# A change to a kernel

A Trainium2 kernel in raw Bass. Each change is traced through the code before it is run; then its result is given, and at the end why.

## The inputs

From the reference program:

~~~python
D_MODEL = 1024
BATCH = 1
SEQ = 2048
DEPTH = 1
DEC_BATCH = 8
DEC_SEQ = 4
PAST_LEN = 8192
PAGE_SIZE = 128
HEAD_DIM = 64
MIX_WIDTH = D_MODEL
ATTN_SCALE = HEAD_DIM ** -0.5
H_A = MIX_WIDTH // 4 // HEAD_DIM
HKV_A = H_A // 2
WIN_A = 128
H_C = MIX_WIDTH // 4 // HEAD_DIM
HKV_C = H_C
C_BRANCHES = ((128, 1), (512, 4), (2048, 16))
WIN_C_MAX = 2048
D_INNER_B = MIX_WIDTH // 2
SSM_HEAD_DIM = 64
H_B = D_INNER_B // SSM_HEAD_DIM
SSM_GROUPS = 2
D_STATE = 128
CONV_K = 4
CONV_DIM = D_INNER_B + 2 * SSM_GROUPS * D_STATE
SSD_CHUNK = 128
D_FF = 4 * D_MODEL
NUM_BUCKETS = 32
REL_MAX_DIST = 2048
BLOCK = 128
EPS = 1e-6
IN_SPLITS = (H_A * HEAD_DIM, HKV_A * HEAD_DIM, HKV_A * HEAD_DIM,
             H_C * HEAD_DIM, HKV_C * HEAD_DIM, HKV_C * HEAD_DIM,
             D_INNER_B, CONV_DIM, H_B)
IN_COLS = sum(IN_SPLITS)
kernel_name = "hymba_swa_ssd_dilated_decoder_step"
~~~

The reference program's inputs, by name, type and shape:

~~~text
x_prompt: float32 [1, 2048, 1024]
x_sample: float32 [8, 4, 1024]
cache_a_k: float32 [1, 8, 128, 2, 64]
cache_a_v: float32 [1, 8, 128, 2, 64]
cache_c_k: float32 [1, 8, 2048, 4, 64]
cache_c_v: float32 [1, 8, 2048, 4, 64]
state_ssm: float32 [1, 8, 8, 64, 128]
state_conv: float32 [1, 8, 3, 1024]
norm_mix_g: float32 [1, 1024]
w_in: float32 [1, 1024, 2824]
a_q_norm_g: float32 [1, 64]
a_k_norm_g: float32 [1, 64]
a_sinks: float32 [1, 4]
c_q_norm_g: float32 [1, 64]
c_k_norm_g: float32 [1, 64]
rel_bias: float32 [32, 8]
conv_w: float32 [1, 4, 1024]
conv_b: float32 [1, 1024]
dt_bias: float32 [1, 8]
a_log: float32 [1, 8]
d_skip: float32 [1, 8]
ssm_norm_g: float32 [1, 512]
w_out: float32 [1, 1024, 1024]
norm_mlp_g: float32 [1, 1024]
w_up: float32 [1, 1024, 4096]
w_down: float32 [1, 4096, 1024]
~~~

## The kernel

This version passes the check below. Parts that the changes do not touch are left out, as marked.

~~~python
from contextlib import ExitStack
import collections
import itertools
import math
import numpy as np
import concourse.bass as bass
from concourse import mybir
from concourse.alu_op_type import AluOpType as ALU
ACT = mybir.ActivationFunctionType
AX = mybir.AxisListType
F32 = mybir.dt.float32
F16 = mybir.dt.float16
# ... lines 13 to 37 left out
    def __init__(self, nc, ctx, stage, before=None):
        self.nc, self.ctx, self.stage, self.before = nc, ctx, stage, before
# ... lines 40 to 66 left out
def tokens(nc, io, before):
    with ExitStack() as ctx:
# ... lines 69 to 198 left out
        def claim(key, bank, sem, n):
            if bank in last_use:
                need[key] = last_use[bank]
            last_use[bank] = (sem, n)
        def take_bank(key, sem):
# ... lines 204 to 207 left out
            claim(key, bank, sem, counts[sem.name])
        for kind, n, j, q in units:
# ... lines 210 to 222 left out
            elif kind == "ahead":
                free_banks = [i for i in range(NPROD - 1, -1, -1) if prod[i] is not order["col", 11][0]]
                ahead_bank[j] = free_banks[j]
                claim(("ahead", j), ahead_bank[j], None, 0)
        def free(eng, *key):
# ... lines 228 to 253 left out
        with nc.Block() as block:
# ... lines 255 to 624 left out
            def _(pe):
# ... lines 626 to 650 left out
                def pair(k):
                    pe.wait_ge(ul_ready, turn_no[0, k] + 1)
                    pe.wait_ge(wl_ready, k + 1)
                    for t in range(2):
                        for q in range(3):
                            if k == 0:
                                free(pe, "prod", 0, t, q)
# ... lines 658 to 660 left out
                def one(n, j, q):
                    free(pe, "prod", n, j, q)
# ... lines 663 to 667 left out
                def z(c):
                    free(pe, "col", c)
# ... lines 670 to 676 left out
                for kind, n, j, q in units:
                    if kind == "line":
                        if j == 0:
                            pe.wait_ge(hot_in, 32)
                        free(pe, "line", j)
# ... lines 682 to 701 left out
                    elif kind == "ahead":
                        free(pe, "ahead", j)
# ... lines 704 to 726 left out
NDENSE, NSPARSE = 2, 6
def core(nc, io, before):
    with ExitStack() as ctx:
# ... lines 730 to 759 left out
        piece = a.sb("piece", [P, 10 * P])
# ... lines 761 to 770 left out
        dense = [a.ps(f"dense{i}", [P, 512]) for i in range(NDENSE)]
        spare = [a.ps(f"spare{i}", [P, 512]) for i in range(NSPARSE)]
# ... lines 773 to 835 left out
        pnt = a.sb("pnt", [NS, 2, 2, P], F16)
        so = a.sb("so", [P, 4, NS])
        so_hi = a.sb("so_hi", [P, 4, NS], F16)
        so_lo = a.sb("so_lo", [P, 4, NS], F16)
        s_top = a.sb("s_top", [P, 2])
        s_den = a.sb("s_den", [P, 4])
        s_rden = a.sb("s_rden", [P, 2])
        s_es = a.sb("s_es", [P, 1])
        s_sink = a.sb("s_sink", [P, 1])
        KC = 9
        b_old = piece[:, 0:512].rearrange("p (k c) -> p k c", c=P)
        b_new = piece[:, 512:528].rearrange("p (k t) -> p k t", t=DEC_T)
        masks = piece[:, 528:592].rearrange("p (k t) -> p k t", t=NS)
        sc = soft[:, 0:640].rearrange("p (k c) -> p k c", c=P + NS)
        b_all = soft[:, 640:768].rearrange("p (k t) -> p k t", t=NS)
        pn = soft[:, 768:832].rearrange("p (k t) -> p k t", t=NS)
        smp_in, piece_in, smp_out, smp_done, smp_taken, smp_turned, smp_copied, smp_step = (
            a.sem("smp_in"), a.sem("piece_in"), a.sem("smp_out"), a.sem("smp_done"), a.sem("smp_taken"), a.sem("smp_turned"), a.sem("smp_copied"), a.sem("smp_step"))
        TURN_Q, SUM_N, TURN_S, TURN_P, SUM_V = 1, 2, 3, 4, 5
        piece_hi, piece_lo = a.sem("piece_hi"), a.sem("piece_lo")
        COPY_Q, EXPS, COPY_P, COPY_O = 1, 6, 7, 8
        KEPT_V, LOW_Q, BIASED, SCORED, TOPPED, SCALED, LOW_P, ADDED, LOW_O = 2, 3, 4, 5, 8, 13, 14, 15, 16
        arrived = list(itertools.accumulate([16 * (4, 2)[i % 2] for i in range(16)] + [16 * (2, 1)[i % 2] for i in range(16)]))
        N_RAW = 72
        js = a.sb("js", [P, 4, OROW])
        jt = a.sb("jt", [P, 2, 256])
        j_m = a.sb("j_m", [P, 4])
        j_e = a.sb("j_e", [P, 4, 4])
        j_w = a.sb("j_w", [P, 4, 4])
        j_den = a.sb("j_den", [P, 2, 4])
        j_f = a.sb("j_f", [P, 4, 4])
        j_hi = a.sb("j_hi", [P, 4, P], F16)
        j_lo = a.sb("j_lo", [P, 4, P], F16)
        js_in, j_step, j_exp, j_ready, j_turned, jh_ready, jl_ready, j_out = (
            a.sem(s) for s in ("js_in", "j_step", "j_exp", "j_ready", "j_turned", "jh_ready", "jl_ready", "j_out"))
        J_STEPS = 12
        held = [(staged[:, :, :].rearrange("p i c -> p (i c)"), 0, 5), (js[:, :, :].rearrange("p k c -> p (k c)")[:, 0:1024], 5, 2),
                (jt[:, :, :].rearrange("p k c -> p (k c)"), 7, 1)]
        state_s = [tile[:, 512 * k:512 * k + 512] for tile, _, many in held for k in range(many)]
        picked_s = [tile[0:NS, 4 * k:4 * k + 4, :].rearrange("p h t -> p (h t)") for tile in (dec, grown) for k in range(2)]
        ss_in, ss_pe, ss_act, ss_dve, ss_pool, ss_out = (a.sem(s) for s in ("ss_in", "ss_pe", "ss_act", "ss_dve", "ss_pool", "ss_out"))
        SX_PE, SB_PE, SCB_PE, SD_PE, SY_PE, SG_PE, SH_PE = 1, 2, 3, 4, 5, 7, (6, 8, 9, 10)
        SB_ACT, SGROWN, SDEC, SSQ, SLOG, SRMS, SHI = 1, 2, 3, 4, 5, 6, 7
        SX_DVE, SLOW, SSEG, SMIX, SSKIP, SM, SLO, SPICK, SADD = 1, 2, 3, 4, 5, 11, 14, (6, 7, 9, 12), (8, 10, 13, 15)
        SZERO, SC_POOL, SGATE, SFADE = 1, 2, 3, 3
        SS_ALL = 16 * 5
        yt_s = y[0:NS, :, :].rearrange("p k c -> p (k c)")
        pu_in, col_out = a.sems("pu_in", 2), a.sems("col_out", 2)
        col_done, col_taken, tap, conv_done, silu_done, conv_out, halo_set = (
            a.sem(s) for s in ("col_done", "col_taken", "tap", "conv_done", "silu_done", "conv_out", "halo_set"))
        mix_of = [io[s].rearrange("(k p) t -> p k t", p=P) for s in ("mix_hi", "mix_lo")]
        tiles_of = io["xc"].rearrange("(k p) t -> p k t", p=P)
        z_of = io["zs"].rearrange("(k p) t -> p k t", p=P)
        ssm_of = [io[s][256:768, :].rearrange("(k p) t -> p k t", p=P) for s in ("mix_hi", "mix_lo")]
        def start(b):
            return PIECES[b][0][0]
        def width(b):
            return sum(w for _, w in PIECES[b])
        def residual(b, i):
            n = (KT * b + i + KT) % NH
            return h[:, n, :] if n < KT else h_more[:, n - KT, :]
        def pieces(b):
            return [(i, s - start(b), w) for i, (s, w) in enumerate(PIECES[b])]
        def tiles_of_block(b):
            out = []
            for kind in (0, 1, 2) if b else (1, 2, 0):
                for t in range(4):
                    n, before_it, step = (4 * b + t) * P, (4 * b + t - 1) * P, 1
                    if kind == 2:
                        n, before_it, step = b * 512 + t, (b - 1) * 512 + t, 4
                    if before_it >= 0 and (t == 0 or kind == 2):
                        out.append((kind, before_it, step, False, False))
                    out.append((kind, n, step, True, before_it >= 0))
            return out
        att = [(3, i, 16, True, False) for i in range(16)]
        att_end = [len(att)]
        for b in range(NB):
            att += tiles_of_block(b)
            att_end.append(len(att))
        real_no = list(itertools.accumulate((int(t[3]) for t in att), initial=0))
# ... lines 916 to 921 stand in the diff
        def scan_parts(c):
            return [("scan", c, part, 0) for part in range(3)]
        def joins(b):
            out = []
            for t in range(4 * b, 4 * b + 4):
                out += [("weigh", t, 0, 0), ("turn", t, 0, 0)]
            return out
        def plan():
            beside = collections.defaultdict(list)
            at = 4 * COL_AHEAD + 1
            for slot in att_slots(0, att_end[0]):
                beside[at].append(slot)
                at += 3
            for n, slot in enumerate(att_slots(att_end[0], att_end[1])):
                beside[at].append(slot)
                at += 4 - n % 2
            for k in range(7):
                beside[38 + 3 * k].append(("sscan", k, 0, 0))
            for c in range(4):
                first, second, third = scan_parts(c)
                beside[at].insert(0, first)
                beside[at + 7].append(second)
                at += 11
                beside[at].append(third)
            for unit in joins(0):
                beside[at].append(unit)
                at += 6 if unit[0] == "weigh" else 0
            for n in range(4):
                for i in range(12):
                    for quarter in range(4):
                        yield "col", n, i, quarter
                        if quarter == 3 and i % 4 == 0 and (n or i):
                            yield "silu", n if i else n - 1, i // 4 - 1 if i else 2, 0
                        if n == 0 and i in (4, 7) and quarter == 0:
                            yield "dt", i // 7, 0, 0
                        yield from beside.pop(48 * n + 4 * i + quarter, [])
                        if n == 3 and quarter == 3 and i in (9, 10):
                            yield "ahead", i - 9, 0, 0
            yield "silu", 3, 2, 0
            for n in sorted(beside):
                yield from beside[n]
            for i in range(KT):
                yield "out", 0, i, 0
            yield "sum", 0, 0, 0
            for i in range(KT):
                yield "norm", 0, i, 0
            for b in range(NB):
                beside = iter(())
                if b + 1 < NB:
                    some = [[] for _ in range(HOST_FROM[b])] + [[s] for s in att_slots(att_end[b + 1], att_end[b + 2])]
                    for c in range(4 * b + 4, 4 * b + 8):
                        x1, x2, x3 = scan_parts(c)
                        some += [[x1], [], [x2], [x3]]
                    j = joins(b + 1)
                    some += [[j[0]], [], [j[1], j[2]], [], [j[3], j[4]], [], [j[5], j[6]], [], [j[7]]]
                    some += [[]] * (56 - len(some))
                    if b == 1:
                        some[1] = some[1] + [("sq", 0, 0, 0)]
                        for k in range(16):
                            some[3 + 3 * k] = some[3 + 3 * k] + [("split", k, 0, 0)]
                            some[5 + 3 * k] = [("sk", k // 2, k % 2, 0)] + some[5 + 3 * k]
                    if b == 2:
                        for k in range(3):
                            some[k + k // 2] = some[k + k // 2] + [("sx", k, 0, 0)]
                        for k in range(16):
                            some[12 + 2 * k] = some[12 + 2 * k] + [("split", 16 + k, 0, 0)]
                            some[13 + 2 * k] = some[13 + 2 * k] + [("sv", k // 2, k % 2, 0)]
                        some[45] = some[45] + [("se", 0, 0, 0)]
                    beside = iter(some)
                for q in range(4):
                    for f in range(HF):
                        yield "up", b, HF * q + f, 0
                        yield from next(beside, [])
                    for i in range(KT):
                        yield "down", b, KT * q + i, 0
                        if q < 3:
                            yield from next(beside, [])
                            continue
                        if i >= 1:
                            yield "y", b, i - 1, 0
                        if b + 1 < NB:
                            for j in OUT_AFTER[i]:
                                yield "out", b + 1, j, 0
                            if i == KT - 2:
                                yield "sum", b + 1, 0, 0
                                yield "norm", b + 1, 0, 0
                                yield "norm", b + 1, 1, 0
                assert not list(beside)
                if b + 1 < NB:
                    yield "norm", b + 1, 2, 0
                    yield "y", b, 7, 0
                    for i in range(3, KT):
                        yield "norm", b + 1, i, 0
            yield "tail", NB - 1, 0, 0
            yield "y", NB - 1, 7, 0
            yield "tail", NB - 1, 1, 0
        units = list(plan())
        slot_of, slot_at, slot_free = {}, [], []
        order, bank_of, need, last_use = {}, {}, {}, {}
        counts = collections.Counter()
        def sk_bank(n, j, s):
            return (0 if 5 + 3 * (2 * n + j) < att_end[2 + 1] - att_end[2] + 4 else 3) + s
        def claim(key, bank, sem, n):
            if bank in last_use:
                need.setdefault(key, []).append(last_use[bank])
            last_use[bank] = (sem, n)
        def col_no(n, i):
            return 12 * n + i + 1 - COL_AHEAD
        for i in range(COL_AHEAD):
            bank, bank_of["col", 0, i] = col_ahead[i]
            last_use[bank] = (col_taken, i + 1)
        for kind, b, i, k in units:
            if kind in ("out", "up", "down") or kind == "col" and k == 0 and col_no(b, i) > 0:
                slot_of[kind, b, i] = len(slot_at)
                slot_at.append((kind, b, i))
            if kind == "col" and k == 0 and col_no(b, i) > 0:
                bank = counts["dense"] % NDENSE
                bank_of["col", b, i] = dense[bank]
                counts["dense"] += 1
                claim(("col", b, i), f"dense{bank}", col_taken, 12 * b + i + 1)
                slot_free.append((col_done, col_no(b, i)))
            if kind in ("out", "sum", "up", "down", "y", "tail"):
                for q, _, _ in pieces(b) if kind in ("out", "sum", "up", "down") else [(0, 0, 0)]:
                    order[kind, b, i, q] = counts[kind]
                    counts[kind] += 1
                    if kind in ("y", "tail"):
                        counts["act" if i % 2 else "dve"] += 1
                        free = (y_act, counts["act"]) if i % 2 else (y_dve, counts["dve"])
                    else:
                        free = ({"out": out_added, "sum": total_log, "up": r_ready, "down": down_added}[kind], counts[kind])
                    if kind in ("y", "tail", "sum"):
# ... lines 1053 to 1058 stand in the diff
                        counts["dense"] += 1
                        claim((kind, b, i, q), f"dense{bank}", *free)
                if kind in ("out", "up", "down"):
                    slot_free.append(({"out": out_done, "up": up_done, "down": down_done}[kind], counts[kind]))
            elif kind == "dt" and b:
                claim(("dt",), 0, dt_act, 6)
            elif kind == "att":
                first, end = b, i
                for key, n in (("O", k - 3), ("P", k - 2), ("S", k - 1)):
                    if first <= n < end and att[n][3]:
                        e = real_no[n] + 1
                        if key == "O":
                            claim(("O", n), 5, o_ready, e)
                        elif key == "P":
                            claim(("P", n, 0), 3, lo_ready, 2 * e - 1)
                            claim(("P", n, 1), 4, lo_ready, 2 * e)
                        else:
                            claim(("S", n), 1, top, e)
                            claim(("S", n), 2, top, e)
            elif kind == "scan":
                c = b
                if i == 0:
                    claim(("X", c), 0, x_ready, c + 1)
                    claim(("B", c), 1, b_ready, c + 1)
                    claim(("CB", c), 2, low_ready, c + 1)
                elif i == 1:
                    claim(("Y", c), 5, skipped, c + 1)
                    claim(("H", c), 0, state_ready, c + 1)
                else:
                    claim(("G", c), 3, g_log, c + 1)
            elif kind == "turn":
                claim(("J", b), 2, jl_ready, b + 1)
            elif kind == "sscan":
                if b == 0:
                    claim(("SSX",), 0, ss_dve, SX_DVE)
                    claim(("SSB",), 1, ss_act, SB_ACT)
                    claim(("SSCB",), 2, ss_dve, SLOW)
                    claim(("SSD",), 5, ss_dve, SSEG)
                elif b == 1:
                    claim(("SSY",), 5, ss_dve, SSKIP)
                elif b >= 3:
                    claim(("SSH", b - 3), 0, ss_dve, SADD[b - 3])
                    claim(("SSH", b - 3), 5, ss_dve, SADD[b - 3])
                    if b == 3:
                        claim(("SSG",), 2, ss_act, SLOG)
            elif kind == "sq":
                claim(("SQ",), 5, smp_step, LOW_Q)
            elif kind == "sk":
                for s in range(2):
                    claim(("SK", b, i), sk_bank(b, i, s), smp_taken, 2 * b + i + 1)
            elif kind == "sx" and b == 0:
                for bank in (0, 1):
                    claim(("SN",), bank, smp_step, SCORED)
                claim(("SR",), 2, smp_step, SCORED)
            elif kind == "sx" and b == 2:
                claim(("SP",), 2, smp_step, LOW_P)
                claim(("SM",), 0, smp_step, LOW_P)
            elif kind == "sv":
                claim(("SV", b, i), 5, smp_taken, 16 + 2 * b + i + 1)
            elif kind == "se":
                claim(("SE",), 5, smp_step, ADDED)
        y_no = {(kind, b, i): n + 1 for n, (kind, b, i) in enumerate((kind, b, i) for kind, b, i, _ in units if kind in ("y", "tail"))}
        y_count = {(b, i): n for n, (b, i) in enumerate((b, i) for kind, b, i, _ in units if kind == "y")}
        def free(eng, *key):
            for sem, n in need.get(key, ()):
                eng.wait_ge(sem, n)
        raw_no = {q: n for n, q in enumerate(q for q in range(len(slot_at)) if slot_at[q][0] != "col" and slot_at[q][1] == 0)}
        def raw(q):
            return q in raw_no
        def home(q):
            kind, b, i = slot_at[q]
            return {"out": i, "up": 8 + i, "down": 40 + i, "col": 72 + (4 + i if i < 8 else i - 8)}[kind]
        def raw_src(q):
            kind, b, i = slot_at[q]
            if kind == "out":
                return io["w_out"][:, i * P:(i + 1) * P].rearrange("(k p) c -> p k c", p=P)
            if kind == "up":
                return io["w_up"][:, i * P:(i + 1) * P].rearrange("(k p) c -> p k c", p=P)
            rows, c = (i // KT) * HF * P, i % KT
            return io["w_down"][rows:rows + HF * P, c * P:(c + 1) * P].rearrange("(k p) c -> p k c", p=P)
# ... lines 1139 to 1154 left out
        with nc.Block() as block:
            @block.sync
            def _(sp):
# ... lines 1158 to 1188 left out
                def load_mix(b):
# ... lines 1190 to 1194 left out
                    sp.wait_ge(up_done, order["up", b - 1, 31, len(PIECES[b - 1]) - 1] + 1)
# ... lines 1196 to 1287 left out
                def load_stok():
                    sp.wait_ge(lo_split, N_RAW)
                    sp.dma_start(piece[0:NS, :], io["tok"][SEQ:TOK, 0:QKV]).then_inc(smp_in, 16)
                    sp.dma_start(s_sink[:, :], bass.AP(io["a_sinks"].tensor, 0, [[1, 4], [0, NS], [1, 1]]), allow_slow_non_contiguous=True).then_inc(smp_in, 16)
                def load_keys(n, j):
# ... lines 1293 to 1297 left out
                    for s in range(2):
                        rows = slice(HD * s, HD * s + HD)
                        sp.dma_start(piece[rows, 0:KC * P], io["c_kt"][n, :, 2 * j + s, :]).then_inc(piece_in, 16)
                        if j == 0:
                            sp.dma_start(piece[rows, KC * P:], io["a_kt"][n, :, s, :]).then_inc(piece_in, 16)
# ... lines 1303 to 1312 left out
                def load_values(n, j):
# ... lines 1314 to 1318 left out
                    sp.dma_start(piece[:, 0:KC * P].rearrange("p (t c) -> p t c", c=P), src).then_inc(piece_in, 16)
                    if j == 0:
                        sp.dma_start(piece[:, KC * P:], io["a_v"][n, :, :]).then_inc(piece_in, 16)
# ... lines 1322 to 1335 left out
                def finish(unit):
# ... lines 1337 to 1356 left out
                    elif kind in ("out", "up", "down"):
# ... lines 1358 to 1409 left out
                for n, unit in enumerate(units):
# ... lines 1411 to 1440 left out
                    if kind == "up" and i == 0 and b == 1:
                        load_stok()
                    if kind == "up" and i == 24 and b + 1 < NB:
                        for j in range(SP_H):
                            load_x(b + 1, j)
                    if kind == "up" and i == 31 and b + 1 < NB:
# ... lines 1447 to 1530 left out
            def _(act):
# ... lines 1532 to 1538 left out
                def take_col(n, i):
                    bank = bank_of["col", n, i]
# ... lines 1541 to 1567 left out
                def out(b, i):
                    for q, off, w in pieces(b):
                        n = order["out", b, i, q]
                        act.wait_ge(out_added, n + 1)
                        if i == 0:
                            if b and q == 0:
                                act.wait_ge(total_done, order["sum", b - 1, 0, len(PIECES[b - 1]) - 1] + 1)
                                act.wait_ge(r2_ready, order["up", b - 1, 31, len(PIECES[b - 1]) - 1] + 1)
# ... lines 1576 to 1581 left out
                def scale(b):
                    for q, off, w in pieces(b):
                        n = order["sum", b, 0, q]
                        act.wait_ge(total_done, n + 1)
                        act.activation(rs[:, off:off + w], bank_of["sum", b, 0, q][:, 0:w], ACT.Ln, bias=eps[:, :], scale=1.0 / D).then_inc(total_log, 1)
# ... lines 1587 to 1592 left out
                def up(b, f):
                    for q, off, w in pieces(b):
                        n = order["up", b, f, q]
# ... lines 1596 to 1598 left out
                        act.activation(r[:, n % 2, 0:w], bank_of["up", b, f, q][:, 0:w], ACT.Relu, scale=1.0 / (WS * HS)).then_inc(r_ready, 1)
                        act.wait_ge(r_ready, n + 1)
                        act.activation(r_hi[:, f % HF, off:off + w], r[:, n % 2, 0:w], ACT.Square).then_inc(rh_ready, 1)
                def take(kind, b, i):
                    bank = bank_of[kind, b, i, 0]
# ... lines 1604 to 1693 left out
                def sampled(kind, part):
# ... lines 1695 to 1697 left out
                    elif kind == "split":
# ... lines 1699 to 1703 left out
                        act.activation(halves[:, 0, 0:w], piece[:, 0:w], ACT.Copy).then_inc(piece_hi, 1)
# ... lines 1705 to 1728 left out
                for kind, b, i, k in units:
                    if kind == "ahead":
                        split(slot_of["out", 0, b])
                    if kind in ("out", "up", "down"):
# ... lines 1733 to 1743 left out
                    elif kind == "up":
                        up(b, i)
# ... lines 1746 to 1762 left out
            def _(dve):
# ... lines 1764 to 1769 left out
                def out(b, i):
                    for q, off, w in pieces(b):
# ... lines 1772 to 1779 left out
                        dve.scalar_tensor_tensor(here, bank_of["out", b, i, q][:, 0:w], 1.0 / WS, here, ALU.mult, ALU.add).then_inc(out_added, 1)
# ... lines 1781 to 1793 left out
                def up(b, f):
                    for q, off, w in pieces(b):
                        n = order["up", b, f, q]
# ... lines 1797 to 1803 left out
                def down(b, i):
                    for q, off, w in pieces(b):
# ... lines 1806 to 1810 left out
                        dve.scalar_tensor_tensor(here, bank_of["down", b, i, q][:, 0:w], HS * HS / WS, here, ALU.mult, ALU.add).then_inc(down_added, 1)
                def take(kind, b, i):
                    bank = bank_of[kind, b, i, 0]
# ... lines 1814 to 2060 left out
                def sampled(kind, n, j):
# ... lines 2062 to 2068 left out
                    if kind == "sq":
                        dve.wait_ge(smp_in, 32)
                        news = ((slice(0, P), piece[0:NS, 384:512]), (slice(P, 384), piece[0:NS, 1024:1280]))
# ... lines 2072 to 2081 left out
                    elif kind == "split":
                        w = (10 - n % 2) * P
                        dve.wait_ge(piece_hi, n + 1)
                        dve.tensor_tensor(halves[:, 1, 0:w], piece[:, 0:w], halves[:, 0, 0:w], ALU.subtract).then_inc(piece_lo, 1)
# ... lines 2086 to 2122 left out
                        return
                    dve.tensor_tensor(j_lo[:, :, :], spare[2][:, :].rearrange("p (a c) -> p a c", c=P), j_hi[:, :, :], ALU.subtract).then_inc(jl_ready, 1)
                for kind, b, i, k in units:
                    if kind == "ahead":
                        split(slot_of["out", 0, b])
                    if kind in ("out", "up", "down"):
                        split(slot_of[kind, b, i] + AHEAD)
                    if kind == "out":
                        out(b, i)
                    elif kind == "norm":
                        norm(b, i)
                    elif kind == "col" and k == 3 and i < KT:
                        conv(b, i)
                    elif kind == "up":
                        up(b, i)
                    elif kind == "down":
                        down(b, i)
                    elif kind in ("y", "tail") and not i % 2:
                        take(kind, b, i)
                    elif kind == "dt":
                        dt(b)
                    elif kind == "att":
                        attention(b, i, k)
                    elif kind == "sscan":
                        sampled_scan(b)
                    elif kind == "scan":
                        (scan_1, scan_2, scan_3)[i](b)
                    elif kind == "weigh":
                        weigh(b)
                    elif kind == "turn":
                        turn(b)
                    elif kind in ("sq", "split", "sk", "sx", "sv", "se"):
                        sampled(kind, b, i)
            @block.tensor
            def _(pe):
                def begin(kind, b, i, q):
                    free(pe, kind, b, i, q)
                    return bank_of[kind, b, i, q]
                def weights(kind, b, i):
                    q = slot_of[kind, b, i]
                    if raw(q):
                        pe.wait_ge(lo_split, raw_no[q] + 1)
                    elif q >= RING_AHEAD:
                        pe.wait_ge(ring_in[q % R], 16 * loads(q))
                    return ring[:, q % R, :, :, :]
                def thrice(bank, w, k, hi, lo, first, last):
                    for j, (part, s) in enumerate(((0, hi), (0, lo), (1, hi))):
                        ins = pe.matmul(bank, w[:, k, part, :], s, start=first and j == 0, stop=last and j == 2, skip_group_check=True)
                    return ins
                def channels(n, i, quarter):
                    if col_no(n, i) <= 0:
                        return
                    if quarter == 0:
                        free(pe, "col", n, i)
                        if i == 0 and n >= 2:
                            pe.wait_ge(pu_in[n % 2], 32)
                    w_s = weights("col", n, i)
                    for kk in range(2 * quarter, 2 * quarter + 2):
                        last = thrice(bank_of["col", n, i][:, :], w_s, kk, pu[:, n % 2, 0, kk, 0:512], pu[:, n % 2, 1, kk, 0:512], kk == 0, kk == KT - 1)
                    if quarter == 3:
                        last.then_inc(col_done, 1)
                def out(b, i):
                    if i == 0:
                        pe.wait_ge(made, 5)
                        pe.wait_ge(mix_in, 32 * (b + 1))
                        pe.wait_ge(jl_ready, 4 * (b + 1))
                    w_s = weights("out", b, i)
                    for q, off, w in pieces(b):
                        bank = begin("out", b, i, q)
                        for kk in range(KT):
                            last = thrice(bank[:, 0:w], w_s, kk, u[:, 0, kk, off:off + w], u[:, 1, kk, off:off + w], kk == 0, kk == KT - 1)
                        last.then_inc(out_done, 1)
                def total(b):
                    for q, off, w in pieces(b):
                        bank = begin("sum", b, 0, q)
                        pe.wait_ge(summed, (KT - 2) * (b + 1))
                        pe.matmul(bank[:, 0:w], ones[:, 0:P], ssum[:, off:off + w], start=True, stop=False)
                    for q, off, w in pieces(b):
                        bank = bank_of["sum", b, 0, q]
                        pe.wait_ge(out_sq, order["out", b, KT - 1, q] + 1)
# ... lines 2203 to 2210 stand in the diff
                            for (j, q, off, w), bank in zip(side, banks):
                                last = thrice(bank[:, 0:w], w_of[j], kk, u[:, 0, kk, off:off + w], u[:, 1, kk, off:off + w], kk == 0, kk == KT - 1)
# ... lines 2213 to 2219 stand in the diff
                        bank = begin("up", b, f, q)
                        for kk in range(KT):
                            last = thrice(bank[:, 0:w], w_s, kk, u[:, 0, kk, off:off + w], u[:, 1, kk, off:off + w], kk == 0, kk == KT - 1)
                        last.then_inc(up_done, 1)
                def down(b, i):
                    w_s = weights("down", b, i)
                    for q, off, w in pieces(b):
                        bank = begin("down", b, i, q)
                        for j in range(HF):
                            if i % KT == 0:
                                pe.wait_ge(rl_ready, order["up", b, HF * (i // KT) + j, q] + 1)
                            last = thrice(bank[:, 0:w], w_s, j, r_hi[:, j, off:off + w], r_lo[:, j, off:off + w], j == 0, j == HF - 1)
                        last.then_inc(down_done, 1)
                def turn_y(b, i):
                    bank = begin("y", b, i, 0)
                    pe.wait_ge(down_added, order["down", b, 3 * KT + i, len(PIECES[b]) - 1] + 1)
                    for t in range(4):
                        last = pe.transpose(bank[:, t * P:(t + 1) * P], residual(b, i)[:, t * P:(t + 1) * P], ident[:, :])
                    last.then_inc(y_done, 1)
                def tail(b, half):
                    bank = begin("tail", b, half, 0)
                    pe.wait_ge(down_added, order["down", b, 3 * KT + 4 * half + 3, len(PIECES[b]) - 1] + 1)
                    for kk in range(4):
                        last = pe.transpose(bank[0:NS, kk * P:(kk + 1) * P], residual(b, 4 * half + kk)[:, 512:BW], ident[:, :])
                    last.then_inc(y_done, 1)
                def give_values(n):
                    kind, _, _, _, prev = att[n]
                    e = real_no[n]
                    pe.wait_ge(v_ready, n + 1)
                    pe.wait_ge(lo_ready, 2 * e + 2)
                    free(pe, "O", n)
                    halves = (0, 1) if prev else (1,)
                    for hh in range(4):
                        kv = place(kind, hh)[3] // HD
                        for half in halves:
                            slot = (n if half else n - 1) % RV
                            for j, (ps, vs) in enumerate(((p_hi, v_hi), (p_hi, v_lo), (p_lo, v_hi))):
                                last = pe.matmul(spare[5][:, hh * (HD + 1):(hh + 1) * (HD + 1)], ps[:, 2 * hh + half, :], vs[:, slot, kv, :],
                                                 start=half == halves[0] and j == 0, stop=half == 1 and j == 2)
                    last.then_inc(o_done, 1)
                def turn_p(n):
                    prev = att[n][4]
                    if n == 0:
                        pe.wait_ge(ident_in, 16)
                        pe.wait_ge(made, 5)
                    pe.wait_ge(p_ready, real_no[n] + 1)
                    for b in range(2):
                        free(pe, "P", n, b)
                        for hh in range(2):
                            for half in ((0, 1) if prev else (1,)):
                                at = (2 * hh + half) * P
                                last = pe.transpose(spare[3 + b][:, at:at + P], p[:, 2 * b + hh, half * P:(half + 1) * P], ident[:, :])
                        last.then_inc(p_turned, 1)
                def score(n):
                    kind, _, _, _, prev = att[n]
                    for m in (n - 1, n)[0 if prev else 1:]:
                        pe.wait_ge(qk_in[m % RK], 16 * (m // RK + 1))
                    free(pe, "S", n)
                    for pair in (((0, 2), (1, 3)) if kind == 0 else ((0, 1), (2, 3))):
                        for half in ((0, 1) if prev else (1,)):
                            slot = (n if half else n - 1) % RK
                            for j, (ql, kl) in enumerate(((0, 0), (0, 1), (1, 0))):
                                for hh in pair:
                                    qs_, ks, at, _, bank, kk = place(kind, hh)
                                    c = kk * 2 * P + half * P
                                    last = pe.matmul(spare[1 + bank][:, c:c + P], qk_t[at:at + HD, n % RK, qs_, ql, :], qk_t[at:at + HD, slot, ks, kl, :],
                                                     start=j == 0, stop=j == 2, skip_group_check=True)
                    last.then_inc(s_done, 1)
                def attention(first, end, k):
                    if first <= k - 3 < end and att[k - 3][3]:
                        give_values(k - 3)
                    if first <= k - 2 < end and att[k - 2][3]:
                        turn_p(k - 2)
                    if first <= k - 1 < end and att[k - 1][3]:
                        score(k - 1)
                def dt(part):
                    if part == 0:
                        return
                    pe.wait_ge(dt_in, 128)
                    pe.wait_ge(dt_step, 9)
                    free(pe, "dt")
# ... lines 2301 to 2306 left out
                def sampled_scan(part):
                    if part == 0:
                        pe.wait_ge(ss_in, 16 * 5)
                        free(pe, "SSX")
# ... lines 2311 to 2313 left out
                        free(pe, "SSB")
# ... lines 2315 to 2317 left out
                        free(pe, "SSCB")
# ... lines 2319 to 2321 left out
                        free(pe, "SSD")
# ... lines 2323 to 2326 left out
                    elif part == 1:
                        pe.wait_ge(ss_dve, SMIX)
                        pe.wait_ge(ss_pool, SC_POOL)
                        free(pe, "SSY")
# ... lines 2331 to 2342 left out
                    elif part >= 3:
# ... lines 2344 to 2346 left out
                        free(pe, "SSH", pair)
# ... lines 2348 to 2352 left out
                        if pair == 0:
                            pe.wait_ge(ss_act, SSQ)
                            free(pe, "SSG")
# ... lines 2356 to 2359 left out
                def scan_1(c):
                    pe.wait_ge(chunk_in[c % 2], 32 * (c // 2 + 1))
                    free(pe, "X", c)
# ... lines 2363 to 2365 left out
                    free(pe, "B", c)
# ... lines 2367 to 2369 left out
                    free(pe, "CB", c)
# ... lines 2371 to 2373 left out
                def scan_2(c):
# ... lines 2375 to 2379 left out
                    free(pe, "Y", c)
# ... lines 2381 to 2390 left out
                    free(pe, "H", c)
# ... lines 2392 to 2394 left out
                def scan_3(c):
                    pe.wait_ge(pair_ready, c + 1)
                    free(pe, "G", c)
# ... lines 2398 to 2402 left out
                def sampled(kind, n, j):
                    bank = spare[5]
                    if kind == "sq":
                        pe.wait_ge(smp_in, 32)
                        free(pe, "SQ")
                        for i, c in enumerate((0, 128, 512, 640, 256, 768, 896)):
                            last = pe.transpose(bank[:, i * NS:(i + 1) * NS], piece[0:NS, c:c + P], ident[0:NS, 0:NS])
                        last.then_inc(smp_turned, 1)
                    elif kind == "sk":
# ... lines 2412 to 2414 left out
                        free(pe, "SK", n, j)
# ... lines 2416 to 2430 left out
                    elif kind == "sx" and n == 0:
                        free(pe, "SN")
# ... lines 2433 to 2439 left out
                        free(pe, "SR")
# ... lines 2441 to 2443 left out
                    elif kind == "sx" and n == 2:
                        pe.wait_ge(smp_step, SCALED)
                        free(pe, "SP")
                        for kind_ in range(4):
                            pe.transpose(spare[2][:, kind_ * P:(kind_ + 1) * P], sc[:, kind_, 0:P], ident[:, :])
                        free(pe, "SM")
# ... lines 2450 to 2452 left out
                    elif kind == "sv":
# ... lines 2454 to 2456 left out
                        free(pe, "SV", n, j)
# ... lines 2458 to 2466 left out
                    elif kind == "se":
                        free(pe, "SE")
# ... lines 2469 to 2473 left out
                def turn(t):
                    pe.wait_ge(j_ready, t + 1)
                    free(pe, "J", t)
# ... lines 2477 to 2479 left out
                for kind, b, i, k in units:
# ... lines 2481 to 2486 left out
                    elif kind == "up":
                        up(b, i)
# ... lines 2489 to 2598 left out
~~~

## The check

Each version is built for the chip and then run in the instruction-level simulator with its race detector on. The run must end, and the outputs must be finite and agree with the reference within bounds. A version can fail by a data race, a semaphore race, a deadlock, NaN or inf, wrong values, a read of memory that it has not written, or a refusal by the build. The simulator fills memory that was never written with NaN and refuses most reads of bytes that still belong to an earlier tile.

## Change 1, to the kernel above

~~~diff
--- before.py
+++ after.py
@@ -916,6 +916,8 @@
         kind0_no = list(itertools.accumulate((int(t[3] and t[0] == 0) for t in att), initial=0))
         BIAS_SLOT = (0, 1, 2, 0)
         HOST_FROM = (1, 1, 4)
+        SIDE = (2, 3, 3, 3)
+        SIDE_BANKS = {(1, 2, 0): 3, (2, 2, 0): 3, (3, 1, 0): 0, (3, 1, 1): 1, (3, 2, 0): 2, (3, 2, 1): 3}
         OUT_AFTER = ((), (), (0, 1), (2, 3), (4, 5), (6, 7), (), ())
         def att_slots(first, end):
             return [("att", first, end, k) for k in range(first, end + 3)]
@@ -1053,6 +1055,9 @@
                         bank = 2 + q if kind == "sum" else 4 + i % 2
                         bank_of[kind, b, i, q] = spare[bank]
                         claim((kind, b, i, q), bank, *free)
+                    elif kind == "up" and (b, i, q) in SIDE_BANKS:
+                        bank_of[kind, b, i, q] = spare[SIDE_BANKS[b, i, q]]
+                        claim((kind, b, i, q), SIDE_BANKS[b, i, q], *free)
                     else:
                         bank = counts["dense"] % NDENSE
                         bank_of[kind, b, i, q] = dense[bank]
@@ -2203,8 +2208,8 @@
                         pe.matmul(bank[:, 0:w], ones[:, 0:P], r[:, (KT - 1) % 2, off:off + w], start=False, stop=True).then_inc(total_done, 1)
                 def up(b, f):
                     if f == 0:
-                        side = [(0, *piece) for piece in pieces(b)] if len(pieces(b)) == NDENSE else [(j, *pieces(b)[0]) for j in range(NDENSE)]
-                        w_of = {j: weights("up", b, j) for j, *_ in side}
+                        side = [(j, *piece) for j in range(SIDE[b]) for piece in pieces(b)]
+                        w_of = {j: weights("up", b, j) for j in range(SIDE[b])}
                         banks = [begin("up", b, j, q) for j, q, _, _ in side]
                         for kk in range(KT):
                             pe.wait_ge(ul_ready, KT * b + kk + 1)
@@ -2213,7 +2218,7 @@
                                 if kk == KT - 1:
                                     last.then_inc(up_done, 1)
                         return
-                    if f < NDENSE // len(pieces(b)):
+                    if f < SIDE[b]:
                         return
                     w_s = weights("up", b, f)
                     for q, off, w in pieces(b):
~~~

### Trace

1. The diff, hunk by hunk.
 - Hunk 1 adds `SIDE = (2, 3, 3, 3)` and `SIDE_BANKS`, which sends up (1,2,0) and (2,2,0) to spare 3, and (3,1,0), (3,1,1), (3,2,0), (3,2,1) to spares 0, 1, 2, 3.
 - Hunk 2 makes those units claim a spare bank, and they no longer advance `counts["dense"]`.
 - Hunk 3 widens the PE group at f == 0 to `SIDE[b]` weight tiles times all pieces.
 - Hunk 4 skips f < `SIDE[b]` afterwards.

2. Shapes of the groups. `PIECES` is not printed. `tail` reads columns `512:BW` of the last block and the keys carry q = 1 only for b = 3, so blocks 0 to 2 are read as one piece and block 3 as two. b = 0 gives j = 0, 1, as before. b = 1 and b = 2 give j = 0, 1, 2: two dense banks plus spare 3. b = 3 gives (0,q0), (0,q1) dense, then spares 0, 1, 2, 3. Every group has distinct banks, because two consecutive dense claims alternate. A spare is [P, 512] fp32, one bank, and a piece is at most 512 wide.

3. Do the `up_done` increments match `order`? `order["up", b, f, q]` runs f first, then q. `side` runs j first, then piece, and increments at `kk == KT - 1` in that order. For b = 3 that is f0q0, f0q1, f1q0, f1q1, f2q0, f2q1. The Trainium skill says matmuls complete in program order, so each count names the right bank. Units f = 1 and 2 return at `if f < SIDE[b]`, so nothing is issued twice.

4. Claims are made at unit f = 1 or 2, but PE writes at f = 0. Does another claim on the same spare fall between?
 - b = 1: `HOST_FROM` is 1, so slot 0 is empty. Slot 1, after f = 1, holds the first att slot (k = first: no give, turn or score) and `sq`, which claims bank 5. Bank 3 is first wanted by P at k = first + 2, slot 3, after f = 3.
 - b = 2: `sx` 0 and 1 sit in slots 0 and 1; `sx` 0 claims banks 0, 1, 2 and no claim is made for `sx` 1. Att starts at slot 4, so P comes at slot 6.
 - b = 3: `beside` is empty, and y and tail use only banks 4 and 5.
 No claim is out of PE order on the shared spare.

5. Do the waits before the new writes cover earlier readers? `begin` calls `free` with the bank's last use.
 - b = 1: spare 3 was last G of chunk 7, released by `g_log`.
 - b = 2: the last claims on it are G or late SK (`sk_bank` base 3), released by `g_log` or `smp_taken`.
 - b = 3: spares 2 and 3 were last `sum` q = 0 and q = 1, released by `total_log`, attached to the Ln that reads the bank. Spare 0 was last H (`state_ready`) and spare 1 last B (`b_ready`), since scans follow att in block 2's hosting. Their producing increments lie partly in unprinted lines.
 These tokens already guard the next claimant of each bank, and `claim` chains them by one token.

6. Is the next user ordered behind the new reads? The release is `(r_ready, counts["up"])`, and the Relu reading `bank_of["up", b, f, q]` carries that increment. P of block 1's hosting then waits for `r_ready`. ACT reaches `up(1, 2)` before the att slot needing P, so no circular wait appears. Any other DVE reader in `up` is in unprinted lines; the dense banks use the same token.

7. Can PE block on something that needs its own matmuls? For b = 3, `total_log` is awaited after `total(3)` was issued, and its producer needs only the sum matmuls. `g_log`, `smp_taken`, `state_ready` and `b_ready` belong to earlier units on every engine. None needs an up of block b.

8. Ring: `w_of` now waits for up to three slots before any of them is used. A load into slot q reuses the place of q − R, so R must be at least 3, and the load must be issued early enough. `R`, `RING_AHEAD` and SP's load lines are left out; b = 1 already held two tiles, now three. In block 3 the count goes from one to three. For q = up 2 and R of 3 the freed entry is out 7, already complete, so nothing printed forms a cycle. Raw splitting touches only block 0, where SIDE is still 2.

9. Accumulation flags: the inner loop starts each bank at kk == 0, j == 0 and interleaves groups in different banks. The Trainium skill limits `first_mm` clearing to one bank across the written quadrants, so no group clears another's bits.

10. Dense parity: for b = 1, up 0 and 1 take c and c + 1, and up 3 takes c + 2, chained to up 0's `r_ready`. For b = 3, up 3 q0 and q1 follow up 0 q0 and q1. `claim` records each, so the changed parity carries through `down` and later `up`. `slot_free` still uses the total `up` count, reached after the last piece.

11. Weighing: no fault is established. The riskiest new access is the early PE write to spare 3 at f = 0 while its claim is made at f = 2; it closes with `HOST_FROM = (1, 1, 4)` and the P stage at k − 2. The remaining doubt is the unprinted ring depth, which could give a deadlock. The forecast is a pass.

Verdict before the run: it passes the check (chance of passing: 85 in 100).

### Result

The version passed the check.

## Why change 1 passed

A near version deadlocked:

~~~text
DeadlockException: Deadlock detected!
simulate(): machine quiescent with 5 timeline(s) still parked — deadlock:
  Core 0: DVE waits for ACT, ACT waits for PE, PE waits for DVE.
  Core 0: DVE is stuck at I-11895 (EventSemaphore, just before kernel.py:1805): core_r_ready (Sem213) is 64 and must be >= 65. ACT I-8011 (Activation, kernel.py:1604) would add 1, but comes 1 instruction after I-8010, where ACT is stuck; 95 more instructions would add to it.
[cut]
~~~

From that version to this one:

~~~diff
--- before.py
+++ after.py
@@ -918,5 +918,5 @@
         HOST_FROM = (1, 1, 4)
         SIDE = (2, 3, 3, 3)
-        SIDE_BANKS = {(1, 2, 0): 0, (2, 2, 0): 0, (3, 1, 0): 0, (3, 1, 1): 1, (3, 2, 0): 2, (3, 2, 1): 3}
+        SIDE_BANKS = {(1, 2, 0): 3, (2, 2, 0): 3, (3, 1, 0): 0, (3, 1, 1): 1, (3, 2, 0): 2, (3, 2, 1): 3}
         OUT_AFTER = ((), (), (0, 1), (2, 3), (4, 5), (6, 7), (), ())
         def att_slots(first, end):
~~~

PE opens every bank of the widened group at f = 0 (`banks = [begin("up", b, j, q) for j, q, _, _ in side]`), yet the claim for j = 2 is made only when unit up 2 is reached. The code's rule: any claim on the same bank between those two points makes PE wait on work it issues later.

That happens in block 2. `some[k + k // 2]` puts `sx` 0 in slot 0, after up 0, and it claims banks 0, 1 and 2 with `(smp_step, SCORED)`. With `(2, 2, 0): 0`, `begin("up", 2, 2, 0)` inherits that wait, while the `sx` 0 matmuls come after up 0 on PE. The message fits: r_ready is 64, which is 32 ups each from blocks 0 and 1, so DVE waits for the first up of block 2, ACT for PE, PE for DVE. The part shown does not print PE's wait; the printed claims make it `(smp_step, SCORED)`, the last use of bank 0 when up 2 claims it.

The kept line is `(2, 2, 0): 3`. `sx` 0 does not touch bank 3, and `HOST_FROM` of 4 delays attention, so no bank-3 claim comes before up 2. The inherited wait is on work of block 1. In block 1 only `sq`, on bank 5, claims in that window, and block 3 hosts nothing.

On a chip. No chip run of this version is shown, and a pass in the simulator leaves that open.

The trace in hindsight. The forecast was right. Step 4 decided it: it found the claim-versus-write window and listed `sx` 0 on banks 0, 1, 2 beside spare 3.

False in step 4: "P at k = first + 2, slot 3" and "so P comes at slot 6". The first tile of blocks 2 and 3 is the one appended with `False`, so the first P comes at k = first + 3: slots 4 and 7. The conclusion stands.

False in step 8: "the freed entry is out 7". `OUT_AFTER` yields out 7 after down 29, then down 30 and 31, so three slots before up 2 is down 31 of the preceding block.

Step 8 rested on the left-out `R` and load lines; the pass settles that doubt for the simulator. Step 5's release producers and step 6's readers partly rested on unprinted lines.

To carry over. When an instruction is moved ahead of the point where its bank is claimed, list every claim on that bank between the two points: one there makes the early instruction wait for work queued behind it.
